# A change to a kernel

A Trainium2 kernel in Tile. Each change is traced through the code before it is run; then its result is given, and at the end why.

## The inputs

From the reference program:

~~~python
D_MODEL = 2048
BATCH = 1
SEQ = 256
DEPTH = 1
M_HEADS = 4
M_HEAD_DIM = 256
M_WIDTH = M_HEADS * M_HEAD_DIM
M_CHUNK = 128
CONV_WIDTH = 4
A_HEADS = 8
A_HEAD_DIM = 128
A_WIDTH = A_HEADS * A_HEAD_DIM
MOBA_BLOCK = 256
MOBA_TOPK = 3
Q_BLOCK = 128
ROPE_THETA = 10000.0
D_FF = 4 * D_MODEL
NORM_EPS = 1e-6
SPLITS = (M_WIDTH, M_WIDTH, M_WIDTH, M_WIDTH, M_HEADS, M_HEADS,
          A_WIDTH, A_WIDTH, A_WIDTH, D_MODEL, D_MODEL)
IN_COLS = 4 * M_WIDTH + 2 * M_HEADS + 3 * A_WIDTH + 2 * D_MODEL
kernel_name = 'mlstm_moba_gated_hybrid_block'
_drawn_inputs = setup_inputs
def setup_inputs(seed: int = 0) -> dict:
    key = jax.random.key(seed)
    ks = jax.random.split(key, 16)
    f32 = jnp.float32
    def gain(k, n):
        return 1.0 + 0.05 * jax.random.normal(k, (DEPTH, n), f32)
    def dense(k, fan_in, fan_out):
        return jax.random.normal(k, (DEPTH, fan_in, fan_out), f32) * (fan_in ** -0.5)
    x = jax.random.normal(ks[0], (BATCH, SEQ, D_MODEL), f32)
    positions = jnp.broadcast_to(jnp.arange(SEQ, dtype=jnp.int32), (BATCH, SEQ))
    f_bias = (jnp.linspace(3.0, 6.0, M_HEADS, dtype=f32)[None, :]
              + 0.1 * jax.random.normal(ks[6], (DEPTH, M_HEADS), f32))
    return {
        'x': x,
        'positions': positions,
        'norm_mix_pre': gain(ks[1], D_MODEL),
        'w_in': dense(ks[2], D_MODEL, IN_COLS),
        'conv_w': jax.random.normal(ks[3], (DEPTH, CONV_WIDTH, 2 * M_WIDTH), f32) * (CONV_WIDTH ** -0.5),
        'conv_b': 0.01 * jax.random.normal(ks[4], (DEPTH, 2 * M_WIDTH), f32),
        'i_bias': 0.1 * jax.random.normal(ks[5], (DEPTH, M_HEADS), f32),
        'f_bias': f_bias,
        'mlstm_norm': gain(ks[7], M_WIDTH),
        'w_branch_m': dense(ks[8], M_WIDTH, D_MODEL),
        'w_branch_a': dense(ks[9], A_WIDTH, D_MODEL),
        'w_out': dense(ks[10], D_MODEL, D_MODEL),
        'norm_mix_post': gain(ks[11], D_MODEL),
        'norm_ffn_pre': gain(ks[12], D_MODEL),
        'w_up': dense(ks[13], D_MODEL, D_FF),
        'w_down': dense(ks[14], D_FF, D_MODEL),
        'norm_ffn_post': gain(ks[15], D_MODEL),
    }
def setup_inputs(seed=0):
    import zlib
    import numpy as np
    out = dict(_drawn_inputs(seed))
    spreads = {}
    factors = {'conv_b': 8.0, 'i_bias': 8.0}
    for name, (base, spread) in spreads.items():
        noise = np.random.default_rng([zlib.crc32(name.encode()), seed]).standard_normal(out[name].shape)
        drawn = base * np.exp(spread * noise) if base else spread * noise
        out[name] = __import__('jax').numpy.asarray(drawn.astype(out[name].dtype))
    for name, factor in factors.items():
        out[name] = (out[name] * factor).astype(out[name].dtype)
    return out
~~~

## The kernel

This version passes the check below.

~~~python
from contextlib import ExitStack
import concourse.bass as bass
import concourse.tile as tile
from concourse import mybir
from concourse._compat import with_exitstack
from concourse.masks import make_identity
F32 = mybir.dt.float32
F32R = mybir.dt.float32r
I32 = mybir.dt.int32
AF = mybir.ActivationFunctionType
ALU = mybir.AluOpType
AX = mybir.AxisListType
PSUM = bass.MemoryType.PSUM
P = 128
T = 256
D = 2048
KT = D // P
MH, MD = 4, 256
AH, AD = 8, 128
MW = MH * MD
AW = AH * AD
DFF = 4 * D
GW = (AW + 2 * MH) // 3
FCH = 1024
NCH = DFF // FCH
EPS = 1e-6
BIG = 3.0e38
S_POST, S_FFN, S_MN, S_CW, S_CB, S_BIAS, S_IF, S_N = 0, 16, 32, 40, 104, 120, 128, 129
INV_FREQ = (
    1.0, 0.86596435, 0.7498942, 0.64938164, 0.56234133, 0.48696753, 0.4216965, 0.36517414,
    0.31622776, 0.27384198, 0.23713736, 0.2053525, 0.17782794, 0.15399265, 0.13335215, 0.1154782,
    0.1, 0.08659643, 0.074989416, 0.064938165, 0.05623413, 0.048696753, 0.04216965, 0.03651741,
    0.03162278, 0.027384195, 0.023713736, 0.020535251, 0.017782794, 0.015399265, 0.013335215,
    0.01154782, 0.01, 0.008659643, 0.0074989423, 0.0064938166, 0.0056234132, 0.0048696753,
    0.004216965, 0.0036517414, 0.0031622779, 0.0027384197, 0.0023713738, 0.002053525,
    0.0017782794, 0.0015399265, 0.0013335214, 0.001154782, 0.001, 0.00086596434, 0.0007498942,
    0.00064938166, 0.0005623413, 0.0004869675, 0.0004216965, 0.0003651741, 0.0003162278,
    0.00027384196, 0.00023713738, 0.0002053525, 0.00017782794, 0.00015399265, 0.00013335215,
    0.00011547819,
)
TWO_PI = (6.28125, 0.0019350051879882812, 3.019813448190689e-07, 1.0253376273028358e-11)
INV_2PI = 0.15915494309189535
PI = 3.14159265358979
RND = 1.5 * 2.0 ** 23
def _order():
    o = [("av", g, u) for g in range(3) for u in range(4)]
    for h in range(AH):
        o += [("q", h), ("k", h)]
        if h % 2:
            o.append(("mv", 0, h // 2))
    light = [("mv", 1, u) for u in range(4)] + [("mo", c) for c in range(8)]
    light += [("gm", 0), ("ga", 0), ("gm", 1), ("ga", 1)]
    for h in range(MH):
        for j, n in enumerate(("mq", "mq", "mk", "mk")):
            o += [(n, 2 * h + j % 2), light[4 * h + j]]
    o += [("gm", 2), ("ga", 2), ("gm", 3), ("ga", 3)]
    for c in range(KT):
        o.append(("br", c))
        if c + 4 < KT:
            o += [("gm", c + 4), ("ga", c + 4)]
    return o
@with_exitstack
def tile_hybrid_block(ctx, tc, xT, pos, pre, small, wa, wi, wo, wu, wd, wpost, out):
    nc = tc.nc
    V, S, G, PE = nc.vector, nc.scalar, nc.gpsimd, nc.tensor
    const = ctx.enter_context(tc.tile_pool(name="const", bufs=1))
    wp = ctx.enter_context(tc.tile_pool(name="wp", bufs=1))
    tmp = ctx.enter_context(tc.tile_pool(name="tmp", bufs=2))
    tiny = ctx.enter_context(tc.tile_pool(name="tiny", bufs=4))
    pa = ctx.enter_context(tc.tile_pool(name="pa", bufs=1))
    pb = ctx.enter_context(ExitStack())
    pt = pb.enter_context(tc.tile_pool(name="pt", bufs=1))
    pacc = ctx.enter_context(tc.tile_pool(name="pacc", bufs=5, space=PSUM))
    psm = ctx.enter_context(tc.tile_pool(name="psm", bufs=3, space=PSUM))
    def t256():
        return tmp.tile([P, T], F32, name="t256", tag="t256", bufs=6)
    def acc_tile():
        return pacc.tile([P, 512], F32, name="acc", tag="acc")
    def sm_tile():
        return psm.tile([P, 512], F32, name="sm", tag="sm")
    ident = const.tile([P, P], F32, name="ident")
    ones = const.tile([P, P], F32, name="ones")
    amask = const.tile([P, 384], F32, name="amask")
    mmask = const.tile([P, 384], F32, name="mmask")
    pre_in = const.tile([P, KT], F32, name="pre_in")
    sm_in = const.tile([P, S_N], F32, name="sm_in")
    x = const.tile([P, KT, T], F32, name="x")
    rcol = const.tile([P, 2], F32, name="rcol")
    rbc = const.tile([P, T], F32, name="rbc")
    cosr = pt.tile([P, T], F32, name="cosr")
    sinr = pt.tile([P, T], F32, name="sinr")
    xw = pa.tile([P, KT, 2, T], F32R, name="xw", tag="xw")
    ha = pa.tile([P, AH, 2, T], F32R, name="ha", tag="ha")
    hm = pa.tile([P, 8, 2, T], F32R, name="hm", tag="hm")
    V.memset(ones, 1.0)
    make_identity(nc, ident)
    G.memset(amask, BIG)
    G.memset(mmask, -BIG)
    for c in (0, 2):
        cs = slice(c * P, (c + 1) * P)
        G.affine_select(out=amask[:, cs], in_=amask[:, cs], pattern=[[-1, P]],
                        compare_op=ALU.is_ge, fill=-BIG, base=0, channel_multiplier=1)
        G.affine_select(out=mmask[:, cs], in_=mmask[:, cs], pattern=[[1, P]],
                        compare_op=ALU.is_ge, fill=BIG, base=0, channel_multiplier=-1)
    def keep_warm(n):
        ps = sm_tile()
        for _ in range(n):
            tc.keep_in_program_order(
                PE.matmul(out=ps[:, 0:P], lhsT=ones, rhs=ones, start=True, stop=True))
    def raw_tile():
        return wp.tile([P, 2048], F32, name="raw", tag="raw", bufs=3)
    def load(src):
        raw = raw_tile()
        nc.sync.dma_start(out=raw[:, 0:src.shape[1]], in_=src)
        return raw
    def split(raw, pool=None, half=1024, pieces=1, between=None):
        parts = []
        for h in range(2):
            if pool is None:
                hi = wp.tile([P, 1024], F32R, name="whi", tag="whi", bufs=4)
                lo = wp.tile([P, 1024], F32R, name="wlo", tag="wlo", bufs=4)
            else:
                hi = pool.tile([P, 1024], F32R, name="ehi", tag="ehi", bufs=2)
                lo = pool.tile([P, 1024], F32R, name="elo", tag="elo", bufs=2)
            n = half // pieces
            for i in range(pieces):
                if between:
                    between(h * pieces + i)
                s = slice(i * n, (i + 1) * n)
                r = raw[:, h * half + i * n:h * half + (i + 1) * n]
                S.copy(out=hi[:, s], in_=r)
                V.tensor_tensor(out=lo[:, s], in0=r, in1=hi[:, s].bitcast(F32), op=ALU.subtract)
            parts.append((hi, lo))
        return parts
    def wk(parts, k, n):
        per = 1024 // n
        hi, lo = parts[k // per]
        s = slice((k % per) * n, (k % per + 1) * n)
        return hi[:, s], lo[:, s]
    def mm_feat(accs, units, mov, k0=0, nk=KT, after_k=None):
        for k in range(nk):
            m = mov(k)
            for acc, parts in zip(accs, units):
                hi, lo = wk(parts, k0 + k, P)
                PE.matmul(out=acc[:, 0:2 * T], lhsT=hi, rhs=m, start=k == 0, stop=False)
                PE.matmul(out=acc[:, 0:T], lhsT=lo, rhs=m[:, 0, :], start=False, stop=k == nk - 1)
            if after_k:
                after_k(k)
    def mm_tok(accs, parts, mov, kbase, start, stop, halves=(0, 1), n=512):
        for k, h in [(k, h) for k in range(4) for h in halves]:
            hi, lo = wk(parts, k, n)
            m = mov(kbase + k)
            ts = slice(h * P, (h + 1) * P)
            acc = accs[h][:, 0:n]
            PE.matmul(out=acc, lhsT=m[:, 0, ts], rhs=hi, start=start and k == 0, stop=False)
            PE.matmul(out=acc, lhsT=m[:, 1, ts], rhs=hi, start=False, stop=False)
            PE.matmul(out=acc, lhsT=m[:, 0, ts], rhs=lo, start=False, stop=stop and k == 3)
    def mm_feat_one(acc, parts, mov):
        for k in range(KT):
            m = mov(k)
            hi, lo = wk(parts, k, P)
            PE.matmul(out=acc[:, 0:T], lhsT=hi, rhs=m[:, 0, :], start=k == 0, stop=False)
            PE.matmul(out=acc[:, 0:T], lhsT=hi, rhs=m[:, 1, :], start=False, stop=False)
            PE.matmul(out=acc[:, 0:T], lhsT=lo, rhs=m[:, 0, :], start=False, stop=k == KT - 1)
    def both(acc):
        b = t256()
        S.copy(out=b, in_=acc[:, T:2 * T])
        s = t256()
        V.tensor_tensor(out=s, in0=acc[:, 0:T], in1=b, op=ALU.add)
        return s
    def split_act(dst, src, scale):
        S.activation(out=dst[:, 0, :], in_=src, func=AF.Copy, scale=scale)
        V.scalar_tensor_tensor(out=dst[:, 1, :], in0=src, scalar=scale,
                               in1=dst[:, 0, :].bitcast(F32), op0=ALU.mult, op1=ALU.subtract)
    def newton(dst, y, v, n):
        a = tiny.tile([P, n], F32, name="rs_a", tag="rs_a")
        V.scalar_tensor_tensor(out=a, in0=y, scalar=-0.5, in1=y, op0=ALU.mult, op1=ALU.mult)
        V.tensor_tensor(out=a, in0=a, in1=v, op=ALU.mult)
        V.scalar_tensor_tensor(out=dst, in0=a, scalar=1.5, in1=y, op0=ALU.add, op1=ALU.mult)
    def rsqrt(dst, v, n):
        i = tiny.tile([P, n], I32, name="rs_i", tag="rs_i")
        y = tiny.tile([P, n], F32, name="rs_y", tag="rs_y")
        V.tensor_single_scalar(out=i, in_=v.bitcast(I32), scalar=1, op=ALU.logical_shift_right)
        V.tensor_scalar(out=y.bitcast(I32), in0=i, scalar1=-1.0, scalar2=float(0x5F3759DF),
                        op0=ALU.mult, op1=ALU.add)
        for it in range(3):
            newton(dst if it == 2 else y, y, v, n)
    def rsqrt_act(dst, v, n, between=None):
        y = tiny.tile([P, n], F32, name="rs_y", tag="rs_y")
        S.activation(out=y, in_=v, func=AF.Sqrt)
        if between:
            between()
        V.reciprocal(out=y, in_=y)
        newton(dst, y, v, n)
    def col_stats(col, sq, root):
        ps = sm_tile()
        for h in range(2):
            for i, q in enumerate(sq):
                tc.keep_in_program_order(
                    PE.matmul(out=ps[:, 2 * h:2 * h + 2], lhsT=q[:, h * P:(h + 1) * P],
                              rhs=ones[:, 0:2], start=i == 0, stop=i == len(sq) - 1))
        v = tiny.tile([P, 2], F32, name="cs_v", tag="cs_v")
        V.tensor_scalar(out=v, in0=ps[:, 0:4].rearrange("p (h t) -> p h t", t=2)[:, :, 0],
                        scalar1=1.0 / D, scalar2=EPS, op0=ALU.mult, op1=ALU.add)
        root(col, v, 2)
    def bc_row(dst, col):
        ps = sm_tile()
        for h in range(2):
            PE.matmul(out=ps[:, h * P:(h + 1) * P], lhsT=col[:, h:h + 1].to_broadcast([P, P]),
                      rhs=ident, start=True, stop=True)
        S.copy(out=dst, in_=ps[:, 0:T])
    sq = tmp.tile([P, T], F32, name="sq", tag="sq", bufs=1)
    def add_square(k, src):
        if k == 0:
            S.activation(out=sq, in_=src, func=AF.Square)
        else:
            q = t256()
            S.activation(out=q, in_=src, func=AF.Square)
            V.tensor_tensor(out=sq, in0=sq, in1=q, op=ALU.add)
    def x_stats(n):
        for k in range(4 * n, 4 * n + 4):
            add_square(k, x[:, k])
        if n == 3:
            col_stats(rcol, [sq], rsqrt)
            bc_row(rbc, rcol)
    def rope_tables():
        p_i = tmp.tile([P, T], I32, name="p_i", tag="t256", bufs=6)
        nc.sync.dma_start(out=p_i, in_=pos.partition_broadcast(P))
        ang, k, kh, kl = t256(), t256(), t256(), t256()
        V.tensor_copy(out=ang, in_=p_i)
        V.tensor_scalar(out=ang, in0=ang, scalar1=sm_in[:, S_IF:S_IF + 1], scalar2=None,
                        op0=ALU.mult)
        V.tensor_scalar(out=k, in0=ang, scalar1=INV_2PI, scalar2=RND, op0=ALU.mult, op1=ALU.add)
        V.tensor_scalar(out=k, in0=k, scalar1=-RND, scalar2=None, op0=ALU.add)
        V.tensor_scalar(out=kh, in0=k, scalar1=RND * 4096, scalar2=-RND * 4096, op0=ALU.add,
                        op1=ALU.add)
        V.tensor_tensor(out=kl, in0=k, in1=kh, op=ALU.subtract)
        for c in TWO_PI:
            V.scalar_tensor_tensor(out=ang, in0=kh, scalar=-c, in1=ang, op0=ALU.mult, op1=ALU.add)
            V.scalar_tensor_tensor(out=ang, in0=kl, scalar=-c, in1=ang, op0=ALU.mult, op1=ALU.add)
        for dst, sh in ((sinr, 0.0), (cosr, PI / 2)):
            a, w = k, kh
            V.tensor_scalar(out=a, in0=ang, scalar1=sh, scalar2=None, op0=ALU.add)
            V.tensor_scalar(out=w, in0=a, scalar1=PI, scalar2=-2 * PI, op0=ALU.is_gt, op1=ALU.mult)
            V.tensor_tensor(out=a, in0=a, in1=w, op=ALU.add)
            V.tensor_scalar(out=a, in0=a, scalar1=-PI, scalar2=PI, op0=ALU.max, op1=ALU.min)
            S.activation(out=dst, in_=a, func=AF.Sin)
            V.tensor_tensor(out=dst, in0=dst, in1=rbc, op=ALU.mult)
        V.tensor_scalar(out=sinr[64:128], in0=sinr[64:128], scalar1=-1.0, scalar2=None,
                        op0=ALU.mult)
    av = pt.tile([P, 2, AW], F32, name="av", tag="t8k", bufs=1)
    mv = pt.tile([P, 2, MH, MD + 2], F32, name="mv", tag="mv", bufs=1)
    V.memset(mv[:, :, :, MD:MD + 2], 1.0)
    def t384(name):
        return pt.tile([P, 384], F32, name=name, tag="t384", bufs=4)
    def rope(acc):
        s = both(acc)
        o = pt.tile([P, T], F32, name="qka", tag="qka", bufs=4)
        r = t256()
        V.tensor_tensor(out=r[0:64], in0=s[64:128], in1=sinr[64:128], op=ALU.mult)
        V.tensor_tensor(out=r[64:128], in0=s[0:64], in1=sinr[0:64], op=ALU.mult)
        V.tensor_tensor(out=o, in0=s, in1=cosr, op=ALU.mult)
        V.tensor_tensor(out=o, in0=o, in1=r, op=ALU.add)
        return o
    def attend(h, q, k):
        ps = sm_tile()
        PE.matmul(out=ps[:, 0:P], lhsT=q[:, 0:P], rhs=k[:, 0:P], start=True, stop=True)
        PE.matmul(out=ps[:, P:3 * P], lhsT=q[:, P:T], rhs=k, start=True, stop=True)
        s = t384("att_s")
        V.tensor_tensor(out=s, in0=ps[:, 0:384], in1=amask, op=ALU.min)
        m = tiny.tile([P, 2], F32, name="att_m", tag="att_m")
        V.reduce_max(out=m[:, 0:1], in_=s[:, 0:P], axis=AX.X)
        V.reduce_max(out=m[:, 1:2], in_=s[:, P:3 * P], axis=AX.X)
        scale = float(AD) ** -0.5
        V.tensor_scalar(out=m, in0=m, scalar1=-scale, scalar2=None, op0=ALU.mult)
        p = t384("att_p")
        z = tiny.tile([P, 2], F32, name="att_z", tag="att_z")
        S.activation(out=p[:, 0:P], in_=s[:, 0:P], func=AF.Exp, bias=m[:, 0:1], scale=scale,
                     accum_out=z[:, 0:1])
        S.activation(out=p[:, P:384], in_=s[:, P:384], func=AF.Exp, bias=m[:, 1:2], scale=scale,
                     accum_out=z[:, 1:2])
        V.reciprocal(out=z, in_=z)
        S.activation(out=p[:, 0:P], in_=p[:, 0:P], func=AF.Copy, scale=z[:, 0:1])
        S.activation(out=p[:, P:384], in_=p[:, P:384], func=AF.Copy, scale=z[:, 1:2])
        pp = sm_tile()
        for b in range(3):
            PE.transpose(out=pp[:, b * P:(b + 1) * P], in_=p[:, b * P:(b + 1) * P], identity=ident)
        pT = t384("att_pT")
        S.copy(out=pT, in_=pp[:, 0:384])
        po = sm_tile()
        cs = slice(h * AD, (h + 1) * AD)
        PE.matmul(out=po[:, 0:T], lhsT=av[:, 0, cs], rhs=pT[:, 0:T], start=True, stop=False)
        PE.matmul(out=po[:, P:T], lhsT=av[:, 1, cs], rhs=pT[:, T:384], start=False, stop=True)
        S.copy(out=ha[:, h, 0, :], in_=po[:, 0:T])
        V.tensor_tensor(out=ha[:, h, 1, :], in0=po[:, 0:T], in1=ha[:, h, 0, :].bitcast(F32),
                        op=ALU.subtract)
    gr = pt.tile([4, 512], F32, name="gr")
    rows = pt.tile([4, 384], F32, name="rows")
    gtmp = pt.tile([4, 512], F32, name="gtmp")
    rc = pt.tile([P, 4, 4], F32, name="rc")
    so = {}
    def gates(pg):
        g = pt.tile([P, 2, 8], F32, name="g")
        for h in range(2):
            V.scalar_tensor_tensor(out=g[:, h, :], in0=pg[h][:, GW - 8:GW], scalar=rcol[:, h:h + 1],
                                   in1=sm_in[:, S_BIAS:S_BIAS + 8], op0=ALU.mult, op1=ALU.add)
        pr = sm_tile()
        for j in range(2):
            for h in range(2):
                PE.matmul(out=pr[0:4, (2 * j + h) * P:(2 * j + h + 1) * P],
                          lhsT=g[:, h, 4 * j:4 * j + 4], rhs=ident, start=True, stop=True)
        V.tensor_copy(out=gr, in_=pr[0:4, :])
        li, f = gr[:, 0:T], gr[:, T:2 * T]
        a, b = gtmp[:, 0:T], gtmp[:, T:2 * T]
        S.activation(out=a, in_=f, func=AF.Abs)
        S.activation(out=a, in_=a, func=AF.Exp, scale=-1.0)
        S.activation(out=a, in_=a, func=AF.Ln, bias=1.0)
        V.scalar_tensor_tensor(out=f, in0=f, scalar=0.0, in1=a, op0=ALU.min, op1=ALU.subtract)
        for h in range(2):
            hs = slice(h * P, (h + 1) * P)
            V.tensor_tensor_scan(out=b[:, hs], data0=ones[0:4, :], data1=f[:, hs], initial=0.0,
                                 op0=ALU.mult, op1=ALU.add)
        V.tensor_tensor(out=li, in0=li, in1=b, op=ALU.subtract)
        m0, m1 = rows[:, 0:P], rows[:, 2 * P:3 * P]
        V.tensor_tensor_scan(out=m0, data0=li[:, 0:P], data1=li[:, 0:P], initial=0.0,
                             op0=ALU.max, op1=ALU.max)
        mp = pt.tile([4, 1], F32, name="mp")
        V.tensor_tensor(out=mp, in0=b[:, P - 1:P], in1=m0[:, P - 1:P], op=ALU.add)
        V.tensor_tensor_scan(out=m1, data0=li[:, P:T], data1=li[:, P:T], initial=mp,
                             op0=ALU.max, op1=ALU.max)
        V.tensor_scalar(out=rows[:, P:2 * P], in0=m1, scalar1=b[:, P - 1:P], scalar2=None,
                        op0=ALU.subtract)
        V.tensor_tensor(out=f[:, 0:P], in0=b[:, 0:P], in1=m0, op=ALU.add)
        V.tensor_tensor(out=f[:, P:T], in0=b[:, P:T], in1=m1, op=ALU.add)
        pc = sm_tile()
        for j in range(4):
            PE.matmul(out=pc[:, 4 * j:4 * j + 4], lhsT=gr[:, j * P:(j + 1) * P],
                      rhs=ident[0:4, 0:4], start=True, stop=True)
        V.tensor_copy(out=rc[:, 0:2].rearrange("p a b -> p (a b)"), in_=pc[:, 0:8])
        S.activation(out=rc[:, 2:4].rearrange("p a b -> p (a b)"), in_=pc[:, 8:16], func=AF.Exp,
                     scale=-1.0)
    def conv(cb, dst, acc):
        s = both(acc)
        m = pt.tile([P, T + 4], F32, name="cv_m", tag="cv_m", bufs=2)
        V.memset(m[:, 0:4], 0.0)
        V.tensor_tensor(out=m[:, 4:], in0=s, in1=rbc, op=ALU.mult)
        o = t256()
        w = sm_in[:, S_CW + 4 * cb:S_CW + 4 * cb + 4]
        S.activation(out=o, in_=m[:, 1:T + 1], func=AF.Identity, scale=w[:, 0:1],
                     bias=sm_in[:, S_CB + cb:S_CB + cb + 1])
        for j in range(1, 4):
            V.scalar_tensor_tensor(out=o, in0=m[:, 1 + j:T + 1 + j], scalar=w[:, j:j + 1], in1=o,
                                   op0=ALU.mult, op1=ALU.add)
        t = t256()
        S.activation(out=t, in_=o, func=AF.Tanh, scale=0.5)
        V.scalar_tensor_tensor(out=dst, in0=t, scalar=1.0, in1=o, op0=ALU.add, op1=ALU.mult)
    def mo_post(c, acc):
        if c == 0:
            so["t"] = pt.tile([P, 8, T], F32, name="sig_o", tag="t8k", bufs=1)
        s = both(acc)
        V.tensor_tensor(out=s, in0=s, in1=rbc, op=ALU.mult)
        S.activation(out=so["t"][:, c], in_=s, func=AF.Tanh, scale=0.5)
    def mlstm(h, qk):
        pbc = sm_tile()
        PE.matmul(out=pbc[:, 0:384], lhsT=ident[0:4, h:h + 1].to_broadcast([4, P]), rhs=rows,
                  start=True, stop=True)
        e = t384("ml_e")
        V.scalar_tensor_tensor(out=e[:, 0:T], in0=pbc[:, 0:T], scalar=rc[:, 0, h:h + 1],
                               in1=mmask[:, 0:T], op0=ALU.subtract, op1=ALU.max)
        V.scalar_tensor_tensor(out=e[:, T:384], in0=pbc[:, T:384], scalar=rc[:, 1, h:h + 1],
                               in1=mmask[:, T:384], op0=ALU.subtract, op1=ALU.max)
        S.activation(out=e, in_=e, func=AF.Exp, scale=-1.0)
        ps = sm_tile()
        for d in range(2):
            PE.matmul(out=ps[:, 0:T], lhsT=qk[:, 2 + d, 0:P], rhs=qk[:, d, :], start=d == 0,
                      stop=d == 1)
        for d in range(2):
            PE.matmul(out=ps[:, T:384], lhsT=qk[:, 2 + d, P:T], rhs=qk[:, d, P:T], start=d == 0,
                      stop=d == 1)
        s = t384("ml_s")
        V.scalar_tensor_tensor(out=s, in0=ps[:, 0:384], scalar=0.25 * MD ** -0.5, in1=e,
                               op0=ALU.mult, op1=ALU.mult)
        hn = pt.tile([P, 2, MD + 2], F32, name="hn", tag="hn", bufs=2)
        p0 = sm_tile()
        PE.matmul(out=p0[:, 0:MD + 2], lhsT=s[:, 0:P], rhs=mv[:, 0, h, :], start=True, stop=True)
        S.copy(out=hn[:, 0], in_=p0[:, 0:MD + 2])
        p1 = sm_tile()
        PE.matmul(out=p1[:, 0:MD + 2], lhsT=s[:, P:T], rhs=mv[:, 0, h, :], start=True, stop=False)
        PE.matmul(out=p1[:, 0:MD + 2], lhsT=s[:, T:384], rhs=mv[:, 1, h, :], start=False, stop=True)
        S.copy(out=hn[:, 1], in_=p1[:, 0:MD + 2])
        den = hn[:, :, MD]
        d = tiny.tile([P, 2], F32, name="ml_d", tag="ml_d")
        V.scalar_tensor_tensor(out=d, in0=den, scalar=-1.0, in1=den, op0=ALU.mult, op1=ALU.max)
        V.tensor_tensor(out=d, in0=d, in1=rc[:, 2:4, h], op=ALU.max)
        V.reciprocal(out=d, in_=d)
        v = tiny.tile([P, 2], F32, name="ml_v", tag="ml_v")
        for t in range(2):
            j = t256()
            S.activation(out=j, in_=hn[:, t, 0:MD], func=AF.Square, scale=d[:, t:t + 1],
                         accum_out=v[:, t:t + 1])
        V.tensor_scalar(out=v, in0=v, scalar1=1.0 / MD, scalar2=EPS, op0=ALU.mult, op1=ALU.add)
        r = tiny.tile([P, 2], F32, name="ml_r", tag="ml_r")
        rsqrt(r, v, 2)
        V.tensor_tensor(out=r, in0=r, in1=d, op=ALU.mult)
        for t in range(2):
            S.activation(out=hn[:, t, 0:MD], in_=hn[:, t, 0:MD], func=AF.Copy,
                         scale=r[:, t:t + 1])
        return hn
    def mlstm_out(h, hn):
        for vt in range(2):
            c = 2 * h + vt
            pT = sm_tile()
            for t in range(2):
                PE.transpose(out=pT[:, t * P:(t + 1) * P], in_=hn[:, t, vt * P:(vt + 1) * P],
                             identity=ident)
            y, z = t256(), t256()
            S.activation(out=y, in_=pT[:, 0:T], func=AF.Copy,
                         scale=sm_in[:, S_MN + c:S_MN + c + 1])
            V.scalar_tensor_tensor(out=z, in0=so["t"][:, c], scalar=1.0, in1=y, op0=ALU.add,
                                   op1=ALU.mult)
            split_act(hm[:, c], z, 0.5)
    steps = []
    def feat_step(src, mov, post, after_k=None):
        st = {}
        def mm(units):
            st["a"] = [acc_tile() for _ in units]
            mm_feat(st["a"], units, mov, after_k=after_k)
        steps.append((src if isinstance(src, list) else [src], mm, lambda: post(*st["a"])))
    def xmov(k):
        return xw[:, k]
    tok_acc = {}
    def tok_step(src, name, grp, u, evac, n=512):
        def mm(units):
            if u == 0:
                tok_acc[name] = [acc_tile(), acc_tile()]
            mm_tok(tok_acc[name], units[0], xmov, 4 * u, u == 0, u == 3, n=n)
        def post():
            if u == 3:
                for h in range(2):
                    evac(grp, h, tok_acc[name][h])
        steps.append(([src], mm, post))
    def av_evac(grp, h, acc):
        n = min(GW, AW - grp * GW)
        S.activation(out=av[:, h, grp * GW:grp * GW + n], in_=acc[:, 0:n], func=AF.Copy,
                     scale=rcol[:, h:h + 1])
        if grp == 2:
            pg.append(acc)
    def mv_evac(grp, h, acc):
        for j in range(2):
            S.activation(out=mv[:, h, 2 * grp + j, 0:MD], in_=acc[:, j * MD:(j + 1) * MD],
                         func=AF.Copy, scale=rcol[:, h:h + 1])
    gt = {}
    mg = {}
    pool = {}
    pg = []
    first_av = []
    qka = {}
    qkm = {}
    heads = {}
    def gate_post(name, acc):
        s = both(acc)
        V.tensor_tensor(out=s, in0=s, in1=rbc, op=ALU.mult)
        g = pa.tile([P, T], F32, name="gt", tag="gt", bufs=8)
        S.activation(out=g, in_=s, func=AF.Tanh, scale=0.5)
        gt[name] = g
    def branch_step(src, c):
        st = {}
        def mm(units):
            st["a"], st["m"] = acc_tile(), acc_tile()
            mm_feat([st["a"]], units, lambda k: ha[:, k], k0=0, nk=8)
            mm_feat([st["m"]], units, lambda k: hm[:, k], k0=8, nk=8)
        def post():
            if c == 0:
                pb.close()
                pool["mg"] = pb.enter_context(tc.tile_pool(name="pmg", bufs=1))
            y = []
            for n in "am":
                s = both(st[n])
                V.scalar_tensor_tensor(out=s, in0=gt.pop(("g" + n, c)), scalar=1.0, in1=s,
                                       op0=ALU.add, op1=ALU.mult)
                y.append(s)
            V.tensor_tensor(out=y[0], in0=y[0], in1=y[1], op=ALU.add)
            if c % 2 == 0:
                mg[c // 2] = pool["mg"].tile([P, 2, 2, T], F32R, name=f"mg{c // 2}")
            split_act(mg[c // 2][:, c % 2], y[0], 0.5)
        steps.append(([src], mm, post))
    def conv_post(n, c, acc):
        h, j = c // 2, c % 2 + (2 if n == "mk" else 0)
        if j == 0:
            qkm[h] = pt.tile([P, 4, T], F32, name="qkm", tag="qkm", bufs=2)
        conv(c + (8 if n == "mk" else 0), qkm[h][:, j], acc)
        if j == 3:
            heads[h] = mlstm(h, qkm.pop(h))
    def rope_post(n, h, acc):
        qka[n] = rope(acc)
        if n == "k":
            attend(h, qka.pop("q"), qka.pop("k"))
    def then(f, *args):
        src, mm, post = steps[-1]
        def both_posts():
            post()
            f(*args)
        steps[-1] = (src, mm, both_posts)
    for i, (n, *a) in enumerate(_order()):
        if n == "av":
            evac = av_evac if a[0] == 2 else (lambda g, h, acc: first_av.append((g, h, acc)))
            tok_step(wa[i], n, a[0], a[1], evac, n=GW)
            if 2 < 4 * a[0] + a[1] < 7:
                then(x_stats, 4 * a[0] + a[1] - 3)
            if a == [1, 3]:
                then(lambda: [av_evac(*f) for f in first_av])
            if a == [2, 0]:
                then(rope_tables)
            if a == [2, 3]:
                then(lambda: gates(pg))
        elif n == "mv":
            tok_step(wi[i - 12], n, a[0], a[1], mv_evac)
        elif n in ("q", "k"):
            feat_step(wi[i - 12], xmov, lambda acc, n=n, h=a[0]: rope_post(n, h, acc))
        elif n == "mo":
            feat_step(wi[i - 12], xmov, lambda acc, c=a[0]: mo_post(c, acc))
        elif n in ("mq", "mk"):
            feat_step(wi[i - 12], xmov, lambda acc, n=n, c=a[0]: conv_post(n, c, acc))
        elif n in ("gm", "ga"):
            feat_step(wi[i - 12], xmov, lambda acc, n=n, c=a[0]: gate_post((n, c), acc))
        else:
            branch_step(wi[i - 12], a[0])
        done = {("mo", 1): 0, ("mo", 5): 1, ("ga", 0): 2, ("ga", 2): 3}.get((n, *a))
        if done is not None:
            then(lambda h=done: mlstm_out(h, heads.pop(h)))
    late = {}
    def mgmov(k):
        return mg[k // 2][:, k % 2]
    def mix_post(c, acc):
        if c == 0:
            late["mixw"] = pa.tile([P, KT, T], F32, name="mixw", tag="ha")
        s = both(acc)
        S.activation(out=late["mixw"][:, c], in_=s, func=AF.Copy,
                     scale=sm_in[:, S_POST + c:S_POST + c + 1])
        add_square(c, s)
        if c == 0:
            S.activation(out=tiny.tile([P, 2], F32, name="warm", tag="warm"), in_=sq[:, 0:2],
                         func=AF.Sqrt)
    def last_mix():
        acc, c = late["acc"], KT - 1
        q = t256()
        S.activation(out=q, in_=acc[:, 0:T], func=AF.Square)
        S.activation(out=late["mixw"][:, c], in_=acc[:, 0:T], func=AF.Copy,
                     scale=sm_in[:, S_POST + c:S_POST + c + 1])
        keep_warm(3)
        col_stats(rcol, [sq, q], rsqrt_act)
        keep_warm(6)
        bc_row(rbc, rcol)
        keep_warm(6)
    def residual():
        mixw = late["mixw"]
        hw = late["hw"] = pa.tile([P, KT, 2, T], F32R, name="hw", tag="xw")
        pin = tc.keep_in_program_order
        for k in range(KT + 3):
            if k < KT:
                pin(V.tensor_tensor(out=mixw[:, k], in0=mixw[:, k], in1=rbc, op=ALU.mult))
            if 0 < k <= KT:
                j = k - 1
                pin(V.tensor_tensor(out=x[:, j], in0=x[:, j], in1=mixw[:, j], op=ALU.add))
                S.activation(out=hw[:, j, 0], in_=x[:, j], func=AF.Copy,
                             scale=sm_in[:, S_FFN + j:S_FFN + j + 1])
                late["sq", j] = t256()
                S.activation(out=late["sq", j], in_=x[:, j], func=AF.Square)
            if k > 2:
                j = k - 3
                pin(V.scalar_tensor_tensor(
                    out=hw[:, j, 1], in0=x[:, j], scalar=sm_in[:, S_FFN + j:S_FFN + j + 1],
                    in1=hw[:, j, 0].bitcast(F32), op0=ALU.mult, op1=ALU.subtract))
    for c in range(KT - 1):
        feat_step(wo[c], mgmov, lambda acc, c=c: mix_post(c, acc))
    def mm_last(units):
        late["acc"] = acc_tile()
        mm_feat_one(late["acc"], units[0], mgmov)
    steps.append(([wo[KT - 1]], mm_last, last_mix))
    def open_mlp():
        pb.close()
        pool["f"] = pb.enter_context(tc.tile_pool(name="pf", bufs=1))
        x1 = late["x1"] = pa.tile([P, 2, D], F32, name="x1", tag="ha")
        late["y"] = pa.tile([P, 2, D], F32, name="y", tag="hm")
        late["wp"] = pool["f"].tile([P, D], F32, name="wp_bc")
        nc.sync.dma_start(out=late["wp"], in_=wpost.partition_broadcast(P))
        late["ssq"] = pool["f"].tile([P, 2, 4], F32, name="ssq")
        for k0 in range(0, KT, 4):
            for h in range(2):
                ps = sm_tile()
                for j in range(4):
                    PE.transpose(out=ps[:, j * P:(j + 1) * P], in_=x[:, k0 + j, h * P:(h + 1) * P],
                                 identity=ident)
                S.copy(out=x1[:, h, k0 * P:(k0 + 4) * P], in_=ps)
    ut = {}
    def up_post(j, i, acc):
        s = both(acc)
        V.tensor_tensor(out=s, in0=s, in1=rbc, op=ALU.mult)
        r = t256()
        V.scalar_tensor_tensor(out=r, in0=s, scalar=0.0, in1=s, op0=ALU.max, op1=ALU.mult)
        if i % 4 == 0:
            ut[j, i // 4] = pool["f"].tile([P, 4, 2, T], F32R, name="ut", tag="ut", bufs=4)
        split_act(ut[j, i // 4][:, i % 4], r, 1.0)
    def x1_squares(k):
        if k == 0:
            late["ss"] = [sm_tile(), sm_tile()]
        q = late.pop(("sq", k))
        for h in range(2):
            PE.matmul(out=late["ss"][h][:, 0:2], lhsT=q[:, h * P:(h + 1) * P], rhs=ones[:, 0:2],
                      start=k == 0, stop=k == KT - 1)
    def first_up(*accs):
        v = tiny.tile([P, 2], F32, name="cs_v", tag="cs_v")
        for h in range(2):
            V.tensor_scalar(out=v[:, h:h + 1], in0=late["ss"][h][:, 0:1], scalar1=1.0 / D,
                            scalar2=EPS, op0=ALU.mult, op1=ALU.add)
        rsqrt_act(rcol, v, 2)
        bc_row(rbc, rcol)
        open_mlp()
        for i, acc in enumerate(accs):
            up_post(0, i, acc)
    def hmov(k):
        return late["hw"][:, k]
    def down_step(j, e, v):
        def mm(units):
            if v == 0:
                tok_acc["d"] = [acc_tile(), acc_tile()]
            mm_tok(tok_acc["d"], units[0], umov(j), 4 * v, v == 0, v == 1)
        def post():
            if v == 0:
                return
            y = late["y"]
            es = slice(e * 512, (e + 1) * 512)
            for h in range(2):
                if j == 0:
                    S.copy(out=y[:, h, es], in_=tok_acc["d"][h])
                elif j < NCH - 1:
                    V.tensor_tensor(out=y[:, h, es], in0=tok_acc["d"][h], in1=y[:, h, es],
                                    op=ALU.add)
                else:
                    last_sum(h, e, tok_acc["d"][h])
                    last_scale(h, e)
        steps.append(([wd[8 * j + 2 * e + v]], mm, post))
    def umov(j):
        return lambda k: ut[j, k // 4][:, k % 4]
    def last_sum(h, e, acc):
        y = late["y"][:, h, e * 512:(e + 1) * 512]
        add = V.tensor_tensor(out=y, in0=acc, in1=y, op=ALU.add)
        q = pool["f"].tile([P, 512], F32, name="q512", tag="q512", bufs=1)
        S.activation(out=q, in_=y, func=AF.Square, accum_out=late["ssq"][:, h, e:e + 1])
        return add
    def last_scale(h, e):
        es = slice(e * 512, (e + 1) * 512)
        y = late["y"][:, h, es]
        V.tensor_tensor(out=y, in0=y, in1=late["wp"][:, es], op=ALU.mult)
    def last_step():
        j, e = NCH - 1, 3
        def mm(units):
            late["acc"] = [acc_tile(), acc_tile()]
            for h in range(2):
                for v in range(2):
                    mm_tok(late["acc"], units[v], umov(j), 4 * v, v == 0, v == 1, halves=(h,))
        def post():
            x1, y = late["x1"], late["y"]
            pin = tc.keep_in_program_order
            es = slice(e * 512, (e + 1) * 512)
            part, v, r, yw = [], [], [], []
            for h in range(2):
                p = tiny.tile([P, 1], F32, name="f_p", tag="f_p")
                V.reduce_sum(out=p, in_=late["ssq"][:, h, 0:3], axis=AX.X)
                V.tensor_scalar(out=p, in0=p, scalar1=1.0 / D, scalar2=EPS, op0=ALU.mult,
                                op1=ALU.add)
                part.append(p)
                v.append(tiny.tile([P, 1], F32, name="f_v", tag="f_v"))
                r.append(tiny.tile([P, 1], F32, name="f_r", tag="f_r"))
                yw.append(pool["f"].tile([P, 512], F32, name=f"yw{h}"))
            def total(h):
                pin(last_sum(h, e, late["acc"][h]))
                pin(V.tensor_tensor(out=yw[h], in0=y[:, h, es], in1=late["wp"][:, es],
                                    op=ALU.mult))
            def rstd(h, between):
                pin(V.tensor_scalar(out=v[h], in0=late["ssq"][:, h, 3:4], scalar1=1.0 / D,
                                    scalar2=part[h], op0=ALU.mult, op1=ALU.add))
                rsqrt_act(r[h], v[h], 1, between)
            def write(h, b):
                bs = slice(b * 512, (b + 1) * 512)
                src = yw[h] if b == e else y[:, h, bs]
                pin(V.scalar_tensor_tensor(out=x1[:, h, bs], in0=src, scalar=r[h],
                                           in1=x1[:, h, bs], op0=ALU.mult, op1=ALU.add))
                nc.sync.dma_start(out=out[h * P:(h + 1) * P, bs], in_=x1[:, h, bs])
            total(0)
            rstd(0, lambda: None)
            write(0, 0)
            total(1)
            write(0, 1)
            rstd(1, lambda: write(0, 2))
            for b in range(4):
                write(1, b)
            write(0, 3)
        steps.append(([wd[8 * j + 6], wd[8 * j + 7]], mm, post))
    for j in range(NCH + 1):
        for i in range(8 if j < NCH else 0):
            if j == 0 and i < 3:
                if i == 0:
                    feat_step([wu[0], wu[1], wu[2]], hmov, first_up, after_k=x1_squares)
            else:
                feat_step(wu[8 * j + i], hmov, lambda a, j=j, i=i: up_post(j, i, a))
        for e in range(4 if j > 0 else 0):
            if j == NCH and e == 3:
                last_step()
                break
            for v in range(2):
                down_step(j - 1, e, v)
    def start_load(i, raw):
        for q in range(4):
            k = 4 * i + q
            nc.sync.dma_start(out=x[:, k:k + 1], in_=xT[:, k:k + 1])
            if k == 0:
                nc.scalar.dma_start(out=pre_in, in_=pre)
            nc.sync.dma_start(out=raw[:, q * GW:(q + 1) * GW], in_=wa[i, :, q * GW:(q + 1) * GW])
    def split_x(k):
        split_act(xw[:, k], x[:, k], pre_in[:, k:k + 1])
    keep_warm(8)
    raws = {}
    units = {}
    for i in range(len(steps) + 1):
        if i < len(steps):
            src = steps[i][0]
            if i < 4:
                if i == 3:
                    nc.sync.dma_start(out=sm_in, in_=small)
                raws[i] = raw_tile()
                start_load(i, raws[i])
                units[i] = [split(raws.pop(i), half=2 * GW, pieces=2,
                                   between=lambda q, i=i: split_x(4 * i + q))]
            elif len(src) < 3:
                units[i] = [split(load(s), half=s.shape[1] // 2) for s in src]
            else:
                third = split(load(src[2]), pool["mg"])
                _, mm, post = steps[i - 1]
                mm(units.pop(i - 1))
                post()
                units[i] = [split(load(s)) for s in src[:2]] + [third]
                residual()
                continue
        if i and i - 1 in units:
            _, mm, post = steps[i - 1]
            mm(units.pop(i - 1))
            post()
def _layout(inputs):
    import numpy as np
    def a(n):
        return np.asarray(inputs[n])
    w = a("w_in")[0]
    o = np.cumsum([0, MW, MW, MW, MW, MH, MH, AW, AW, AW, D, D])
    def feat(m):
        k, c = m.shape
        return m.reshape(k // P, P, c // P, P).transpose(2, 1, 0, 3).reshape(c // P, P, k)
    def tok(m, n=512):
        k, c = m.shape
        return (m.reshape(k // 512, 4, P, c // n, n).transpose(3, 0, 2, 1, 4)
                .reshape(-1, P, 4 * n))
    mq, mk, mv, mo, mi, mf, aq, ak, av, gm, ga = (w[:, o[i]:o[i + 1]] for i in range(11))
    br = np.concatenate([feat(a("w_branch_a")[0]), feat(a("w_branch_m")[0])], axis=2)
    wa = tok(np.concatenate([av, mi, mf], axis=1), GW)
    units = {"mv": tok(mv).reshape(2, 4, P, 2048),
             "q": feat(aq), "k": feat(ak), "mq": feat(mq), "mk": feat(mk), "mo": feat(mo),
             "gm": feat(gm), "ga": feat(ga), "br": br}
    wi = np.stack([units[n][tuple(i)] for n, *i in _order()[12:]])
    wd = a("w_down")[0]
    wd = np.concatenate([tok(wd[j * FCH:(j + 1) * FCH]) for j in range(NCH)])
    def col(v):
        return v.reshape(-1, P).T
    cw = a("conv_w")[0].reshape(4, 16, P).transpose(2, 1, 0).reshape(P, 64)
    bias = np.broadcast_to(np.concatenate([a("i_bias")[0], a("f_bias")[0]]), (P, 8))
    invf = np.array(INV_FREQ * 2, np.float32)[:, None]
    small = np.concatenate(
        [col(a("norm_mix_post")[0]), col(a("norm_ffn_pre")[0]),
         col(a("mlstm_norm")[0]), cw, col(a("conv_b")[0]), bias, invf], axis=1)
    xT = a("x")[0].reshape(T, KT, P).transpose(2, 1, 0)
    arrays = [xT, a("positions")[0], col(a("norm_mix_pre")[0]), small, wa, wi, feat(a("w_out")[0]),
              feat(a("w_up")[0]), wd, a("norm_ffn_post")[0]]
    return [np.ascontiguousarray(v) for v in arrays]
_NAMES = ("xT", "pos", "pre", "small", "wa", "wi", "wo", "wu", "wd", "wpost")
def kernel(**inputs):
    import numpy as _np
    import concourse.bacc as _bacc
    import concourse.tile as _tile
    from concourse import mybir as _mybir
    from concourse.bass_utils import run_bass_kernel_spmd as _run
    nc = _bacc.Bacc("TRN2", target_bir_lowering=False, num_devices=1)
    arrays, args = {}, []
    for name, v in zip(_NAMES, _layout(inputs)):
        arrays[f"in_{name}_dram"] = v
        args.append(nc.dram_tensor(f"in_{name}_dram", v.shape, _mybir.dt.from_np(v.dtype),
                                   kind="ExternalInput").ap())
    args.append(nc.dram_tensor("out_0_dram", (T, D), F32, kind="ExternalOutput").ap())
    with _tile.TileContext(nc, schedule_with_timeline_sim=True) as tc:
        tile_hybrid_block(tc, *args)
    r = _run(nc, [arrays], core_ids=[0])
    return _np.asarray(r.results[0]["out_0_dram"]).reshape(1, T, D)
~~~

## The check

Each version is built for the chip and then run in the instruction-level simulator with its race detector on. The run must end, and the outputs must be finite and agree with the reference within bounds. A version can fail by a data race, a semaphore race, a deadlock, NaN or inf, wrong values, a read of memory that it has not written, or a refusal by the build. The simulator fills memory that was never written with NaN and refuses most reads of bytes that still belong to an earlier tile. Tile gives a tile its slot at its first write; tiles of one tag take their slots in the order in which the code first writes them, while other ready work may be reordered; a deadlock over slots is found when the kernel is built.

## Change 1, to the kernel above

~~~diff
--- before.py
+++ after.py
@@ -20,7 +20,7 @@
 MW = MH * MD
 AW = AH * AD
 DFF = 4 * D
-GW = (AW + 2 * MH) // 3
+GW, GS = (512, 260, 260), (0, 512, 772)
 FCH = 1024
 NCH = DFF // FCH
 EPS = 1e-6
@@ -302,7 +302,7 @@
     def gates(pg):
         g = pt.tile([P, 2, 8], F32, name="g")
         for h in range(2):
-            V.scalar_tensor_tensor(out=g[:, h, :], in0=pg[h][:, GW - 8:GW], scalar=rcol[:, h:h + 1],
+            V.scalar_tensor_tensor(out=g[:, h, :], in0=pg[h][:, GW[2] - 8:GW[2]], scalar=rcol[:, h:h + 1],
                                    in1=sm_in[:, S_BIAS:S_BIAS + 8], op0=ALU.mult, op1=ALU.add)
         pr = sm_tile()
         for j in range(2):
@@ -440,8 +440,8 @@
                     evac(grp, h, tok_acc[name][h])
         steps.append(([src], mm, post))
     def av_evac(grp, h, acc):
-        n = min(GW, AW - grp * GW)
-        S.activation(out=av[:, h, grp * GW:grp * GW + n], in_=acc[:, 0:n], func=AF.Copy,
+        n = min(GW[grp], AW - GS[grp])
+        S.activation(out=av[:, h, GS[grp]:GS[grp] + n], in_=acc[:, 0:n], func=AF.Copy,
                      scale=rcol[:, h:h + 1])
         if grp == 2:
             pg.append(acc)
@@ -504,9 +504,9 @@
     for i, (n, *a) in enumerate(_order()):
         if n == "av":
             evac = av_evac if a[0] == 2 else (lambda g, h, acc: first_av.append((g, h, acc)))
-            tok_step(wa[i], n, a[0], a[1], evac, n=GW)
-            if 2 < 4 * a[0] + a[1] < 7:
-                then(x_stats, 4 * a[0] + a[1] - 3)
+            tok_step(wa[i, :, 0:4 * GW[a[0]]], n, a[0], a[1], evac, n=GW[a[0]])
+            if 4 <= 4 * a[0] + a[1] < 8:
+                then(x_stats, 4 * a[0] + a[1] - 4)
             if a == [1, 3]:
                 then(lambda: [av_evac(*f) for f in first_av])
             if a == [2, 0]:
@@ -716,7 +716,8 @@
             nc.sync.dma_start(out=x[:, k:k + 1], in_=xT[:, k:k + 1])
             if k == 0:
                 nc.scalar.dma_start(out=pre_in, in_=pre)
-            nc.sync.dma_start(out=raw[:, q * GW:(q + 1) * GW], in_=wa[i, :, q * GW:(q + 1) * GW])
+            nc.sync.dma_start(out=raw[:, q * 512:(q + 1) * 512],
+                              in_=wa[i, :, q * 512:(q + 1) * 512])
     def split_x(k):
         split_act(xw[:, k], x[:, k], pre_in[:, k:k + 1])
     keep_warm(8)
@@ -730,7 +731,7 @@
                     nc.sync.dma_start(out=sm_in, in_=small)
                 raws[i] = raw_tile()
                 start_load(i, raws[i])
-                units[i] = [split(raws.pop(i), half=2 * GW, pieces=2,
+                units[i] = [split(raws.pop(i), pieces=2,
                                    between=lambda q, i=i: split_x(4 * i + q))]
             elif len(src) < 3:
                 units[i] = [split(load(s), half=s.shape[1] // 2) for s in src]
@@ -761,7 +762,10 @@
                 .reshape(-1, P, 4 * n))
     mq, mk, mv, mo, mi, mf, aq, ak, av, gm, ga = (w[:, o[i]:o[i + 1]] for i in range(11))
     br = np.concatenate([feat(a("w_branch_a")[0]), feat(a("w_branch_m")[0])], axis=2)
-    wa = tok(np.concatenate([av, mi, mf], axis=1), GW)
+    ag = np.concatenate([av, mi, mf], axis=1)
+    wa = np.zeros((12, P, 2048), np.float32)
+    for g in range(3):
+        wa[4 * g:4 * g + 4, :, :4 * GW[g]] = tok(ag[:, GS[g]:GS[g] + GW[g]], GW[g])
     units = {"mv": tok(mv).reshape(2, 4, P, 2048),
              "q": feat(aq), "k": feat(ak), "mq": feat(mq), "mk": feat(mk), "mo": feat(mo),
              "gm": feat(gm), "ga": feat(ga), "br": br}
~~~

### Trace

1. The hunks, in order.
- Constants: `GW` 344 becomes widths (512, 260, 260) with starts `GS` (0, 512, 772); the sum is 1032, as 3 × 344 was.
- `gates`: reads PSUM columns 252:260 of the group-2 accumulators instead of 336:344.
- `av_evac`: width and start in `av` come from `GW[grp]`, `GS[grp]`.
- Step list: source `wa[i, :, 0:4*GW]`, matmul width `n=GW[g]`; `x_stats` 0..3 moves from the posts of steps 3..6 to steps 4..7.
- `start_load`: four DMAs of 512 columns fill `raw[:, 0:2048]`.
- First four `split` calls: `half` takes its default 1024; tags `whi`, `wlo`.
- `_layout`: `wa` becomes [12, 128, 2048], zero padded.

2. Host layout. `ag` is [2048, 1032]. `tok(m, 512)` reshapes to (4, 4, 128, 1, 512), then to (4, 128, 2048). For n = 260 it gives (4, 128, 1040), stored in `wa[4g:4g+4, :, :1040]`. Unit u, column k·n + c holds weight row 512u + 128k + p. Slices 0:512, 512:772 and 772:1032 cover `ag` exactly once. `mi`, `mf` sit at 1024:1032, which is 252:260 inside group 2.

3. Steps 0..3, group 0. `start_load` writes `raw[:, 0:512]` up to `raw[:, 1536:2048]`, all of a [128, 2048] tile. `split` with `half=1024, pieces=2` has n = 512 and reads `h*1024 + i*512`: 0, 512, 1024, 1536. It writes `hi[:, 0:512]` and `hi[:, 512:1024]`, the full tile. `between(h*2+i)` still calls `split_x` for k = 4i..4i+3, after their DMAs. `wk(parts, k, 512)`: per = 2; k = 0 gives part 0, 0:512; k = 1 part 0, 512:1024; k = 3 part 1, 512:1024. The output `accs[h][:, 0:512]` is 512 fp32 columns, 2 KiB. The Trainium skill (PSUM — Partial Sum Buffer) allows one matmul output up to 512 fp32 columns, one bank. Group 0 reads only written bytes.

4. Steps 4..11, the load and split. `len(src) < 3`, so `split(load(s), half=s.shape[1] // 2)`. The source has 1040 columns; `load` writes `raw[:, 0:1040]`; half = 520. With `pieces=1`, `S.copy(out=hi[:, s], in_=r)` writes `hi[:, 0:520]` from raw 0:520 (h = 0) and 520:1040 (h = 1); `lo` likewise. Part 0 thus holds k = 0, 1 at 0:260 and 260:520; part 1 holds k = 2, 3 at the same columns. Columns 520:1024 of each `whi`/`wlo` tile receive no write.

5. Does `wk` follow that layout? The lines are `per = 1024 // n`, `hi, lo = parts[k // per]`, `s = slice((k % per) * n, (k % per + 1) * n)`. The layout needs per = 2. With the old width, 1024 // 344 = 2, since 3 × 344 = 1032 exceeds 1024. With 260, 3 × 260 = 780 and 4 × 260 = 1040, so per = 3. By hand:
- k = 0: part 0, 0:260. Correct.
- k = 1: part 0, 260:520. Correct.
- k = 2: 2 // 3 = 0, part 0, columns 520:780. The k = 2 weights lie in part 1, 0:260.
- k = 3: part 1, columns 0:260, which are the k = 2 weights, multiplied with `xw[:, kbase+3]`.

In `mm_tok` for step 4, k = 2, h = 0, `PE.matmul(out=acc, lhsT=m[:, 0, ts], rhs=hi, ...)` reads `hi[:, 520:780]`, bytes 2080..3120 per partition. That is inside the 1024-column tile, so the builder's slicing has no bound to refuse. No instruction writes these bytes under this tile.

6. Whose bytes are they? `whi` has `bufs=4` and each step takes two tiles. Steps 0..3 take tiles 0..7, so every one of the four slots has been used, and after this change each use writes all 1024 columns (step 3 above). Step 4's part 0 is tile 8 and must reuse a slot. Its columns 520:780 still hold finite group-0 weights of an earlier tile, not NaN fill. The simulator refuses most reads of bytes that still belong to an earlier tile. The `lo[:, 520:780]` read two matmuls later has the same defect. It recurs in all eight steps 4..11 and depends on no ordering.

7. PSUM slots with `x_stats` moved. Tag `acc` has 5 slots. Group 0 takes two and group 1 two more; both pairs wait in `first_av` until the post of step 7. Group 2 first writes at step 8 and needs two: one free slot and one released by `av_evac`. `av_evac` needs `rcol`, which `col_stats` produces through PE matmuls into an `sm` tile (separate pool, 3 slots). The loop issues `post()` of step 7 before `mm` of step 8, so those matmuls and the evacuations are written ahead of group 2's first write. No slot cycle follows from the printed order.

8. Order inside the post of step 7. `then(x_stats, 3)` is applied before `then(lambda: [av_evac(*f) ...])`, and `both_posts` runs the older post first: `tok_step`'s post fills `first_av`, `x_stats(3)` writes `rcol` and `rbc`, then `av_evac` reads `rcol`. `rope_tables` at step 8 reads `rbc` afterwards. `x_stats(0)` at step 4 writes `sq` first with `k == 0`, and all of `x` was loaded in steps 0..3. Every read has its writer earlier in the code.

9. `av_evac` ranges: grp 0, n = 512, 0:512; grp 1, n = 260, 512:772; grp 2, n = min(260, 252) = 252, 772:1024. `av` is covered once. `gates` reads 252:260 of accumulators written over 0:260, the `mi`/`mf` columns of step 2. These indices agree.

10. Legality and space. No on-chip tile changes shape; only the DRAM `wa` grows. The fp32r matmul gets width 260, even, 1040 bytes per slice with 4-byte aligned starts; on a width rule for float32r the Trainium skill does not say. The strided DRAM source has contiguous rows of 4160 bytes on a plain `nc.sync` DMA.

11. Weighing. The build should go through: slices stay in bounds and step 7 found no slot cycle. Steps 0..3 run cleanly. The first fault is certain on every schedule: the k = 2 matmul of step 4 reads `whi` columns 520:780, unwritten under that tile and left by an earlier one. The wrong weights at k = 3 would give wrong values only at the final comparison, later than that read. NaN is unlikely because the stale bytes are finite. The version is expected to stop on a read of another tile's data.

Verdict before the run: it reads memory that it has not written, or goes out of bounds (chance of passing: 1 in 100).

### Result

The version read memory that it had not written, or went out of bounds.

~~~text
RuntimeError: Attempt to read data for sbuf tensor whi_323 (id: 48) accessed memory that's potentially conflicting with
  - whi_223 (line 120, id: 38)
~~~

## Trying a fix

Step 5 found it: `wk` computes 3 for width 260. The message's reader, `whi_323` (id 48), fits step 4's part 0, and `whi_223` (line 120, id 38) the earlier slot owner of step 6. A repair must make `wk` count two blocks per part.

~~~diff
--- before.py
+++ after.py
@@ -134,5 +134,5 @@
         return parts
     def wk(parts, k, n):
-        per = 1024 // n
+        per = 8 if n == P else 2
         hi, lo = parts[k // per]
         s = slice((k % per) * n, (k % per + 1) * n)
~~~

At width 260, k = 2 and 3 now read part 1 at 0:260 and 260:520, all written by `split`. Widths 512 and 128 keep 2 and 8 blocks, so the other callers are untouched. No tile or slot count changes. The remaining risk is what the early stop hid: the later `x_stats` and its order against group 2, whose writers all come first in the code. The index ranges of `av` and `gates` agree, so a pass is likely. Chance of passing: 93 in 100.

The patched version passed the check.

The run confirms that two blocks per part at width 260 removes the refused read, and that the forecast's worry about the moved `x_stats` came to nothing in the simulator; the patched version was not run on a chip. The patch cures the fault. It adds no ordering and gives up no part of the change. Its constant 2 holds for the widths used here, 260 and 512, as each unit has four k-slices over two parts.

## Why change 1 failed

The rule comes from the code: `split(load(s), half=s.shape[1] // 2)` puts two of a unit's four k-slices in each part for `mm_tok`, so `wk` must use `per` = 2 there, whatever the width. The line `per = 1024 // n` gave that in the passing kernel only by arithmetic: 1024 // 344 and 1024 // 512 are both 2.

By the code a chip would be harmed too: stale and misplaced weights would enter `av` columns 512:1024 and the gates (not run).

The trace in hindsight. Step 5 decided it, on the written range that step 4 had shown. Step 6 assumed how slots are reused; the message bears out an earlier `whi` tile but does not say which step's tile it is. The recurrence in later units and the `lo` read were not tested alone.

The builds settle step 10's doubt for the build: width 260 in float32r was accepted. They also bear out step 7, since no slot deadlock was reported. The pass of the patched version agrees with steps 2, 8 and 9 on the layout, the order and the index ranges.

To carry over. When a change alters a slice width, recompute every integer division that derives a packing count from it, such as `1024 // n`, and compare the slices read with the columns the writer fills for each index.
